# Wider buffering of the late gathered context rows beside the 'dots' projection, with the row deal and Hyena input edges rearranged to fit

A Trainium2 kernel in raw Bass, reviewed for correctness before it was run.

## The reference

~~~python
import math
import jax
import jax.numpy as jnp
from jax import lax
import numpy as np
D_MODEL = 1024
BATCH = 1
SEQ = 512
DEPTH = 2
GRID_W = 64
CTX_LEN = 256
EPS = 1e-6
RET_HEADS = 8
RET_DV = D_MODEL // RET_HEADS
RET_DK = RET_DV // 2
RET_CHUNK = 128
ROPE_BASE = 10000.0
CONF_WIDTH = D_MODEL // 2
CONF_TAPS = 31
HY_WIDTH = D_MODEL // 2
HY_ORDER = 2
HY_SHORT_TAPS = 3
HY_BANDS = 16
HY_EMB = 2 * HY_BANDS + 1
HY_HIDDEN = 64
HY_DECAY_SHORT_PCT = 0.3
HY_DECAY_LONG_PCT = 1.5
HY_DECAY_TARGET = 1e-2
PEER_HEADS = 8
PEER_NKEYS = 128
PEER_EXPERTS = PEER_NKEYS * PEER_NKEYS
PEER_DKEY = D_MODEL // PEER_HEADS
PEER_TOPK = 16
PEER_TOKEN_BLOCK = 128
N_BRANCH = 3
OFF_Q = 0
OFF_K = OFF_Q + RET_HEADS * RET_DK
OFF_V = OFF_K + RET_HEADS * RET_DK
OFF_G = OFF_V + RET_HEADS * RET_DV
OFF_CONF = OFF_G + RET_HEADS * RET_DV
OFF_HY = OFF_CONF + 2 * CONF_WIDTH
OFF_GATE = OFF_HY + (HY_ORDER + 1) * HY_WIDTH
IN_COLS = OFF_GATE + N_BRANCH * D_MODEL
kernel_name = "hybrid_retention_conformer_hyena_peer_dit"
def rms_norm(x, gain):
    xf = x.astype(jnp.float32)
    y = xf * lax.rsqrt(jnp.mean(xf * xf, axis=-1, keepdims=True) + EPS)
    return (y * gain.astype(jnp.float32)).astype(x.dtype)
def modulate(h, shift, scale):
    return h * (1 + scale) + shift
def adaln(cvec, w, b):
    m = (jax.nn.silu(cvec) @ w + b)[:, None, :]
    return jnp.split(m, 6, axis=-1)
def depthwise_conv(x, w, b):
    taps = w.shape[0]
    left = (taps - 1) // 2
    y = lax.conv_general_dilated(
        x, w[:, None, :].astype(x.dtype), window_strides=(1,),
        padding=[(left, taps - 1 - left)],
        dimension_numbers=('NWC', 'WIO', 'NWC'),
        feature_group_count=x.shape[-1])
    return y + b.astype(x.dtype)
def split_heads(a, d):
    return a.astype(jnp.float32).reshape(a.shape[0], a.shape[1], -1, d)
def grid_rope_angles(rows):
    rr, cc = jnp.meshgrid(jnp.arange(rows, dtype=jnp.float32),
                          jnp.arange(GRID_W, dtype=jnp.float32), indexing='ij')
    row = rr.reshape(-1)
    col = cc.reshape(-1)
    n_freq = RET_DK // 4
    inv = ROPE_BASE ** (-jnp.arange(n_freq, dtype=jnp.float32) / n_freq)
    ang = jnp.concatenate([row[:, None] * inv, col[:, None] * inv], axis=-1)
    return jnp.cos(ang), jnp.sin(ang)
def apply_rope(x, cos, sin):
    xp = x.reshape(x.shape[:-1] + (-1, 2))
    x0, x1 = xp[..., 0], xp[..., 1]
    c = cos[None, :, None, :]
    s = sin[None, :, None, :]
    return jnp.stack([x0 * c - x1 * s, x0 * s + x1 * c], axis=-1).reshape(x.shape)
def retention_chunkwise(q, k, v, log_g, s0):
    B, L, H, dk = q.shape
    dv = v.shape[-1]
    C = RET_CHUNK
    n = L // C
    qc = q.reshape(B, n, C, H, dk)
    kc = k.reshape(B, n, C, H, dk)
    vc = v.reshape(B, n, C, H, dv)
    idx = jnp.arange(C, dtype=jnp.float32)
    diff = idx[:, None] - idx[None, :]
    dmask = jnp.where(diff[None] >= 0,
                      jnp.exp(jnp.maximum(diff, 0.0)[None] * log_g[:, None, None]), 0.0)
    scores = jnp.einsum('bnihd,bnjhd->bnhij', qc, kc) * dmask
    intra = jnp.einsum('bnhij,bnjhe->bnihe', scores, vc)
    k_dec = kc * jnp.exp((C - 1 - idx)[:, None] * log_g[None, :])[:, :, None]
    chunk_kv = jnp.einsum('bnjhd,bnjhe->nbhde', k_dec, vc)
    g_chunk = jnp.exp(C * log_g)[None, :, None, None]
    def step(s, kv):
        return g_chunk * s + kv, s
    _, s_before = lax.scan(step, s0, chunk_kv)
    q_dec = qc * jnp.exp((idx + 1)[:, None] * log_g[None, :])[:, :, None]
    cross = jnp.einsum('bnihd,nbhde->bnihe', q_dec, s_before)
    return (intra + cross).reshape(B, L, H, dv)
def retention_final_states(k, v, log_g):
    L = k.shape[1]
    t = jnp.arange(L, dtype=jnp.float32)
    wf = jnp.exp((L - 1 - t)[:, None] * log_g[0][None, :])
    wb = jnp.exp(t[:, None] * log_g[1][None, :])
    s_f = jnp.einsum('blhd,lh,blhe->bhde', k, wf, v)
    s_b = jnp.einsum('blhd,lh,blhe->bhde', k, wb, v)
    return s_f, s_b
def bidir_retention(q, k, v, log_g, s0_f, s0_b):
    o_f = retention_chunkwise(q, k, v, log_g[0], s0_f)
    fl = lambda a: jnp.flip(a, axis=1)
    o_b = fl(retention_chunkwise(fl(q), fl(k), fl(v), log_g[1], s0_b))
    return o_f + o_b
def retention_branch(q, k, v, g, s0_f, s0_b, lp):
    o = bidir_retention(q, k, v, lp['log_g'], s0_f, s0_b)
    mu = jnp.mean(o, axis=-1, keepdims=True)
    var = jnp.mean(jnp.square(o - mu), axis=-1, keepdims=True)
    o = (o - mu) * lax.rsqrt(var + EPS)
    o = o.reshape(o.shape[0], o.shape[1], -1) * lp['ret_gn_g'].astype(jnp.float32)
    return (o.astype(g.dtype) * jax.nn.silu(g)) @ lp['w_br_ret']
def conformer_branch(pc, lp):
    a, b = jnp.split(pc, 2, axis=-1)
    h = depthwise_conv(a * jax.nn.sigmoid(b), lp['conf_dw_w'], lp['conf_dw_b'])
    hf = h.astype(jnp.float32)
    mu = jnp.mean(hf, axis=-1, keepdims=True)
    var = jnp.mean(jnp.square(hf - mu), axis=-1, keepdims=True)
    hn = (hf - mu) * lax.rsqrt(var + EPS) * lp['conf_ln_g'].astype(jnp.float32) + lp['conf_ln_b'].astype(jnp.float32)
    return jax.nn.silu(hn).astype(pc.dtype) @ lp['w_br_conf']
def hyena_filters(L, lp):
    f32 = jnp.float32
    t = jnp.arange(L, dtype=f32)
    t_norm = t / max(L - 1, 1)
    w_ang = 2.0 * math.pi * t / L
    bands = jnp.linspace(1e-4, HY_BANDS - 1, HY_BANDS, dtype=f32)
    feat = jnp.concatenate([t_norm[:, None], jnp.cos(w_ang[:, None] * bands),
                            -jnp.sin(w_ang[:, None] * bands)], axis=-1)
    freq = lp['hy_freq'].astype(f32)
    h = jnp.sin(freq * (feat @ lp['hy_w1'].astype(f32) + lp['hy_b1'].astype(f32)))
    h = jnp.sin(freq * (h @ lp['hy_w2'].astype(f32) + lp['hy_b2'].astype(f32)))
    h = (h @ lp['hy_w3'].astype(f32) + lp['hy_b3'].astype(f32)).reshape(L, HY_ORDER, 2, HY_WIDTH)
    deltas = jnp.abs(jnp.linspace(math.log(HY_DECAY_TARGET) / HY_DECAY_LONG_PCT,
                                  math.log(HY_DECAY_TARGET) / HY_DECAY_SHORT_PCT, HY_WIDTH, dtype=f32))
    window = jnp.exp(-t_norm[:, None] * deltas[None, :])
    h = h * window[:, None, None, :]
    h_fwd = h[:, :, 0]
    h_bwd = h[:, :, 1]
    taps = jnp.concatenate([h_fwd, jnp.zeros_like(h_fwd[:1]), jnp.flip(h_bwd[1:], axis=0)], axis=0)
    taps = taps * lax.rsqrt(jnp.sum(taps * taps, axis=0, keepdims=True) + EPS)
    return jnp.fft.rfft(taps, axis=0)
def hyena_branch(ph, filt_fft, lp):
    L = ph.shape[1]
    ph = depthwise_conv(ph, lp['hy_short_w'], lp['hy_short_b'])
    v, x1, x2 = jnp.split(ph, 3, axis=-1)
    z = v.astype(jnp.float32)
    bias = lp['hy_bias'].astype(jnp.float32)
    for o, gate in enumerate((x1, x2)):
        zf = jnp.fft.rfft(z, n=2 * L, axis=1)
        y = jnp.fft.irfft(zf * filt_fft[None, :, o, :], n=2 * L, axis=1)[:, :L]
        z = gate.astype(jnp.float32) * (y + z * bias[o])
    return z.astype(ph.dtype) @ lp['w_br_hy']
def mixer_block(p, s0_f, s0_b, rope, filt_fft, lp):
    q = split_heads(p[..., OFF_Q:OFF_K], RET_DK)
    k = split_heads(p[..., OFF_K:OFF_V], RET_DK) * RET_DK ** -0.5
    v = split_heads(p[..., OFF_V:OFF_G], RET_DV)
    if rope is not None:
        q = apply_rope(q, rope[0], rope[1])
        k = apply_rope(k, rope[0], rope[1])
    b_ret = retention_branch(q, k, v, p[..., OFF_G:OFF_CONF], s0_f, s0_b, lp)
    b_conf = conformer_branch(p[..., OFF_CONF:OFF_HY], lp)
    b_hy = hyena_branch(p[..., OFF_HY:OFF_GATE], filt_fft, lp)
    g_ret, g_conf, g_hy = jnp.split(jax.nn.sigmoid(p[..., OFF_GATE:]), N_BRANCH, axis=-1)
    return (g_ret * b_ret + g_conf * b_conf + g_hy * b_hy) @ lp['w_out']
def peer_ffn(h, w_q, sub_keys, u_tab, v_tab):
    B, L, D = h.shape
    T = B * L
    ht = h.reshape(T, D)
    q = (ht @ w_q).astype(jnp.float32).reshape(T, PEER_HEADS, 2, PEER_DKEY // 2)
    s = jnp.einsum('thpd,hpkd->thpk', q, sub_keys.astype(jnp.float32))
    s_top, i_top = lax.top_k(s, PEER_TOPK)
    cand_s = s_top[:, :, 0, :, None] + s_top[:, :, 1, None, :]
    cand_i = i_top[:, :, 0, :, None] * PEER_NKEYS + i_top[:, :, 1, None, :]
    best_s, best_j = lax.top_k(cand_s.reshape(T, PEER_HEADS, -1), PEER_TOPK)
    experts = jnp.take_along_axis(cand_i.reshape(T, PEER_HEADS, -1), best_j, axis=-1)
    gates = jax.nn.softmax(best_s, axis=-1)
    n_blk = T // PEER_TOKEN_BLOCK
    def expert_block(args):
        hb, eb, gb = args
        a = jnp.einsum('tkd,td->tk', u_tab[eb], hb)
        w = (jax.nn.gelu(a.astype(jnp.float32)) * gb).astype(hb.dtype)
        return jnp.einsum('tk,tkd->td', w, v_tab[eb])
    out = lax.map(expert_block, (ht.reshape(n_blk, PEER_TOKEN_BLOCK, D),
                                 experts.reshape(n_blk, PEER_TOKEN_BLOCK, -1),
                                 gates.reshape(n_blk, PEER_TOKEN_BLOCK, -1)))
    return out.reshape(B, L, D)
def setup_inputs(seed: int = 0) -> dict:
    key = jax.random.key(seed)
    ks = iter(jax.random.split(key, 40))
    def nrm(shape, scale):
        return jax.random.normal(next(ks), shape, jnp.float32) * scale
    D = D_MODEL
    hh = np.arange(RET_HEADS, dtype=np.float64)
    gamma0 = 1.0 - 2.0 ** (-5.0 - hh)
    base_logit = jnp.asarray(np.log(gamma0) - np.log1p(-gamma0), dtype=jnp.float32)
    return {
        'x': nrm((BATCH, SEQ, D), 1.0),
        'c': nrm((BATCH, D), 1.0),
        'ctx': nrm((BATCH, CTX_LEN, D), 1.0),
        'c_ctx': nrm((D,), 1.0),
        'ada_w': nrm((DEPTH, D, 6 * D), 0.5 * D ** -0.5),
        'ada_b': nrm((DEPTH, 6 * D), 0.02),
        'norm1_g': 1.0 + nrm((DEPTH, D), 0.02),
        'norm2_g': 1.0 + nrm((DEPTH, D), 0.02),
        'w_in': nrm((DEPTH, D, IN_COLS), D ** -0.5),
        'ret_decay_logit': base_logit + nrm((DEPTH, 2, RET_HEADS), 0.05),
        'ret_gn_g': 1.0 + nrm((DEPTH, RET_HEADS * RET_DV), 0.02),
        'w_br_ret': nrm((DEPTH, RET_HEADS * RET_DV, D), (RET_HEADS * RET_DV) ** -0.5),
        'conf_dw_w': nrm((DEPTH, CONF_TAPS, CONF_WIDTH), CONF_TAPS ** -0.5),
        'conf_dw_b': nrm((DEPTH, CONF_WIDTH), 0.02),
        'conf_ln_g': 1.0 + nrm((DEPTH, CONF_WIDTH), 0.02),
        'conf_ln_b': nrm((DEPTH, CONF_WIDTH), 0.02),
        'w_br_conf': nrm((DEPTH, CONF_WIDTH, D), CONF_WIDTH ** -0.5),
        'hy_short_w': nrm((DEPTH, HY_SHORT_TAPS, (HY_ORDER + 1) * HY_WIDTH), HY_SHORT_TAPS ** -0.5),
        'hy_short_b': nrm((DEPTH, (HY_ORDER + 1) * HY_WIDTH), 0.02),
        'hy_w1': nrm((DEPTH, HY_EMB, HY_HIDDEN), HY_EMB ** -0.5),
        'hy_b1': nrm((DEPTH, HY_HIDDEN), 0.02),
        'hy_freq': 1.0 + nrm((DEPTH, HY_HIDDEN), 0.1),
        'hy_w2': nrm((DEPTH, HY_HIDDEN, HY_HIDDEN), HY_HIDDEN ** -0.5),
        'hy_b2': nrm((DEPTH, HY_HIDDEN), 0.02),
        'hy_w3': nrm((DEPTH, HY_HIDDEN, 2 * HY_ORDER * HY_WIDTH), HY_HIDDEN ** -0.5),
        'hy_b3': nrm((DEPTH, 2 * HY_ORDER * HY_WIDTH), 0.02),
        'hy_bias': nrm((DEPTH, HY_ORDER, HY_WIDTH), 0.5),
        'w_br_hy': nrm((DEPTH, HY_WIDTH, D), HY_WIDTH ** -0.5),
        'w_out': nrm((DEPTH, D, D), D ** -0.5),
        'peer_wq': nrm((DEPTH, D, PEER_HEADS * PEER_DKEY), D ** -0.5),
        'peer_keys': nrm((DEPTH, PEER_HEADS, 2, PEER_NKEYS, PEER_DKEY // 2), (PEER_DKEY // 2) ** -0.5),
        'peer_u': nrm((DEPTH, PEER_EXPERTS, D), D ** -0.5),
        'peer_v': nrm((DEPTH, PEER_EXPERTS, D), 1.0),
        'final_g': 1.0 + nrm((D,), 0.02),
    }
def reference(x, c, ctx, c_ctx, ada_w, ada_b, norm1_g, norm2_g, w_in, ret_decay_logit, ret_gn_g,
              w_br_ret, conf_dw_w, conf_dw_b, conf_ln_g, conf_ln_b, w_br_conf, hy_short_w, hy_short_b,
              hy_w1, hy_b1, hy_freq, hy_w2, hy_b2, hy_w3, hy_b3, hy_bias, w_br_hy, w_out, peer_wq,
              peer_keys, peer_u, peer_v, final_g):
    L = x.shape[1]
    Lc = ctx.shape[1]
    ROWS = L // GRID_W
    rope = grid_rope_angles(ROWS)
    for l in range(DEPTH):
        last = l == DEPTH - 1
        lp = {
            'log_g': jax.nn.log_sigmoid(ret_decay_logit[l].astype(jnp.float32)),
            'ret_gn_g': ret_gn_g[l], 'w_br_ret': w_br_ret[l],
            'conf_dw_w': conf_dw_w[l], 'conf_dw_b': conf_dw_b[l],
            'conf_ln_g': conf_ln_g[l], 'conf_ln_b': conf_ln_b[l], 'w_br_conf': w_br_conf[l],
            'hy_short_w': hy_short_w[l], 'hy_short_b': hy_short_b[l],
            'hy_w1': hy_w1[l], 'hy_b1': hy_b1[l], 'hy_freq': hy_freq[l],
            'hy_w2': hy_w2[l], 'hy_b2': hy_b2[l], 'hy_w3': hy_w3[l], 'hy_b3': hy_b3[l],
            'hy_bias': hy_bias[l], 'w_br_hy': w_br_hy[l], 'w_out': w_out[l],
        }
        mod = adaln(c, ada_w[l], ada_b[l])
        mod_c = adaln(c_ctx[None, :], ada_w[l], ada_b[l])
        u_c = modulate(rms_norm(ctx, norm1_g[l]), mod_c[0], mod_c[1])
        if last:
            pk_c = u_c @ w_in[l][:, OFF_K:OFF_V]
            pv_c = u_c @ w_in[l][:, OFF_V:OFF_G]
        else:
            p_c = u_c @ w_in[l]
            pk_c = p_c[..., OFF_K:OFF_V]
            pv_c = p_c[..., OFF_V:OFF_G]
        s_f, s_b = retention_final_states(split_heads(pk_c, RET_DK) * RET_DK ** -0.5,
                                          split_heads(pv_c, RET_DV), lp['log_g'])
        u = modulate(rms_norm(x, norm1_g[l]), mod[0], mod[1])
        p = u @ w_in[l]
        x = x + mod[2] * mixer_block(p, s_f, s_b, rope, hyena_filters(L, lp), lp)
        x = x + mod[5] * peer_ffn(modulate(rms_norm(x, norm2_g[l]), mod[3], mod[4]),
                                  peer_wq[l], peer_keys[l], peer_u[l], peer_v[l])
        if not last:
            zero = jnp.zeros_like(s_f)
            ctx = ctx + mod_c[2] * mixer_block(p_c, zero, zero, None, hyena_filters(Lc, lp), lp)
            ctx = ctx + mod_c[5] * peer_ffn(modulate(rms_norm(ctx, norm2_g[l]), mod_c[3], mod_c[4]),
                                            peer_wq[l], peer_keys[l], peer_u[l], peer_v[l])
    return rms_norm(x, final_g)
_drawn_inputs = setup_inputs
def setup_inputs(seed=0):
    import zlib
    import numpy as np
    out = dict(_drawn_inputs(seed))
    spreads = {}
    factors = {'ret_gn_g': 3.674,
     'conf_dw_b': 2.823,
     'conf_ln_g': 3.759,
     'conf_ln_b': 3.597,
     'final_g': 2.863}
    for name, (base, spread) in spreads.items():
        noise = np.random.default_rng([zlib.crc32(name.encode()), seed]).standard_normal(out[name].shape)
        drawn = base * np.exp(spread * noise) if base else spread * noise
        out[name] = jnp.asarray(drawn.astype(out[name].dtype))
    for name, factor in factors.items():
        out[name] = (out[name] * factor).astype(out[name].dtype)
    return out
~~~

## The kernel before

This version passed the check below.

Parts that the change does not touch are left out, as marked.

~~~python
import math
from contextlib import ExitStack
import numpy as np
import concourse.bass as bass
from concourse import mybir
F32 = mybir.dt.float32
U32 = mybir.dt.uint32
F32R = mybir.dt.float32r
BF16 = mybir.dt.bfloat16
ALU = mybir.AluOpType
ACT = mybir.ActivationFunctionType
AX = mybir.AxisListType
ds = bass.ds
P = 128
D = 1024
KC = D // P
SEQ, CTX = 512, 256
DEPTH = 2
EPS = 1e-6
GRID_W = 64
HEADS, DK, DV = 8, 64, 128
TAPS, HALF = 31, 15
CW = HW = 512
CT4 = CW // P
EMB, HID = 33, 64
NK = 128
TOPK = 16
NMIX, NQ = 92, 8
LOW = -3.0e38
# ... lines 30 to 35 left out
NPAR = _at
class Count:
    def __init__(self, nc, stack, name):
        self.sem = stack.enter_context(nc.semaphore(name))
# ... lines 40 to 44 left out
def build(nc, xT, cT, ctxT, final_g, ada, mix, peer_u, peer_uv, peer_rows, peer_v, par, hw1, hw2, hw3, keys, k_mats, k_rope,
          k_dec, k_decc, k_feat_x, k_feat_c, k_win_x, k_win_c, k_dft_x, k_dft_c, out):
    stack = ExitStack()
    with stack:
        M0 = -(-(14208 + NPAR + 267) // 8) * 8
        kept = stack.enter_context(nc.sbuf_tensor("kept", [P, M0], F32))
        sb_at = nc.sbuf_base - 4 * M0
        arena = stack.enter_context(nc.sbuf_tensor("arena", [P, 53200 - M0], F32))
        ps = stack.enter_context(nc.psum_tensor("psum", [P, 8, 512], F32))
        spec_d = nc.dram_tensor("spec_scratch", (2, 2, P, 4 * 2 * 512), F32, kind="Internal").ap()
        gate_d = nc.dram_tensor("gate_scratch", (NK, P, SEQ), F32, kind="Internal").ap()
        ctx_rows_d = nc.dram_tensor("ctx_rows_scratch", (2, P, D), F32, kind="Internal").ap()
        ctx_ids_d = nc.dram_tensor("ctx_ids_scratch", (2, P, P), U32, kind="Internal").ap()
        ctx_gates_d = nc.dram_tensor("ctx_gates_scratch", (2, P, P), F32, kind="Internal").ap()
# ... lines 59 to 90 left out
        rows_free, dots_ready, gelu_ready = new("expert_rows_free"), new("dots_ready"), new("small_gelu_ready")
        ctx_in, ctx_free, ctx_gelu = new("ctx_slots_loaded"), new("ctx_rows_free"), new("ctx_gelu_ready")
        ctx_rows_in = [new(f"ctx_rows_loaded_{k}") for k in range(6)]
        short_begun = new("short_filter_begun")
# ... lines 95 to 104 left out
        def area(at, *shape):
            n = int(np.prod(shape))
            v = flat(at, n)
            if len(shape) == 2:
                v = v.rearrange("p (a b) -> p a b", b=shape[1])
            if len(shape) == 3:
                v = v.rearrange("p (a b c) -> p a b c", b=shape[1], c=shape[2])
            return v
        T_OF = {"X": SEQ, "C": CTX}
# ... lines 114 to 131 left out
        SEG = {"X": 0, "C": 1}
# ... lines 133 to 156 left out
        def load_ahead(eng, n):
            at, j = place[0] + 4, 0
            ahead = order[at:at + n]
            while j < len(ahead):
                kind, l, first = ahead[j]
                whole = 4
# ... lines 163 to 213 left out
            dve.wait_ge(block_hi.sem, block_hi.at(n + (k + 1)))
            dve.tensor_tensor(ring_lo[:, k % 4, :], ring[:, k % 4, :], hi2[:, k % 2, :].bitcast(F32), ALU.subtract)\
               .then_inc(block_lo.sem, 1)
        def skewed(eng, n, prepare, finish, begun, more):
            if not begun:
                prepare(0, 0)
            if n > 4:
                with eng.Fori(0, n // 4 - 1) as i:
                    for k in range(4):
                        prepare(4 * i, k + 1)
                        finish(i, k)
            for k in range(4):
                if k < 3 or more:
                    prepare(n - 4, k + 1)
                finish(n // 4 - 1, k)
        def skewed_after_norm(n, prepare, finish):
            for j in range(n):
                if 2 < j + 1 < n:
                    prepare(4 * ((j + 1) // 4), (j + 1) % 4)
                finish(j // 4, j % 4)
        def pe_split_block(pe, hi2, first, n0, j, k, x, T):
            pe.wait_ge(block_lo.sem, block_lo.at(j + (n0 + k + 1)))
            pe.wait_ge(bank_free.sem, bank_free.at(j + (first + k + 1)))
            for kc in range(KC):
                c = slice(kc * P, (kc + 1) * P)
                last = pe_products(pe, ps[:, k, 0:T], (hi2[:, k % 2, c], ring_lo[:, k, c]),
                                   (x[0][:, kc, :], x[1][:, kc, :]), kc == 0, kc == KC - 1)
            last.then_inc(blocks_done.sem, 1)
        def pe_split_linear(pe, hi2, first, n0, n, x, T):
            with pe.Fori(0, n // 4) as i:
                for k in range(4):
                    pe_split_block(pe, hi2, first, n0, 4 * i, k, x, T)
        def pe_linear_after_norm(pe, hi2, n, x, T):
            for j in range(2, n):
                pe_split_block(pe, hi2, 0, 0, 4 * (j // 4), j % 4, x, T)
        ctx_weight = area(M0 + 38312, P)
        ctx_id = area(M0 + 38160, P).bitcast(U32)
        ctx_gate = area(M0 + 38032, P)
        ctx_h = area(M0 + 37008, D)
        ctx_out = area(8192, D)
        FIRST_ROWS = 5
        NORM_ROWS = {"dots": 2, "adds": 3}
        LATE_ROWS = {"dots": 24, "adds": 32}
        first_bufs = [area(M0 + 12800 + 1024 * k, D) for k in range(3)] + [area(M0 + 16384 + 1024 * k, D) for k in range(2)]
        ring_bufs = [area(M0 + 20600 + 1024 * k, D) for k in range(6)]
        late_bufs = {"dots": [area(M0 + 18552 + 1024 * k, D) for k in range(2)],
                     "adds": [area(6144, D), area(7168, D)] + [area(M0 + 18552 + 1024 * k, D) for k in range(2)]}
        first_rows_in = [new(f"first_ctx_rows_loaded_{k}") for k in range(FIRST_ROWS)]
        late_rows_in = [new(f"late_ctx_rows_loaded_{k}") for k in range(4)]
        def ctx_place(kind, q):
            late = P - LATE_ROWS[kind]
            if q < FIRST_ROWS:
                return first_bufs[q], first_rows_in[q], 1
            if q < late:
                k = (q - FIRST_ROWS) % 6
                return ring_bufs[k], ctx_rows_in[k], (q - FIRST_ROWS) // 6 + 1
            n = len(late_bufs[kind])
            k = (q - late) % n
            return late_bufs[kind][k], late_rows_in[k], (q - late) // n + 1
        def gather_ctx(pool, kind, first, end):
            late = P - LATE_ROWS[kind]
            table = peer_v if kind == "adds" else peer_rows
            for q in range(first, end):
                to, landed, _ = ctx_place(kind, q)
                back = 6 if q < late else len(late_bufs[kind])
                if q - back >= (FIRST_ROWS if q < late else late):
                    pool.wait_ge(ctx_free.sem, ctx_free.at(q - back + 1))
                pool.indirect_dma_start(to, None, table, bass.IndirectOffsetOnAxis(ap=ctx_id[:, q:q + 1], axis=0))\
                    .then_inc(landed.sem, 16)
        def ctx_rows(dve, kind, first, end):
            for q in range(first, end):
                x, landed, turns = ctx_place(kind, q)
                dve.wait_ge(landed.sem, landed.at(16 * turns))
                if kind == "dots":
                    last = dve.tensor_tensor_reduce(x, x, ctx_h, 1.0, 0.0, ALU.mult, ALU.add, ctx_weight[:, q:q + 1])
                else:
                    dve.drain()
                    last = dve.scalar_tensor_tensor(ctx_out, x, ctx_weight[:, q:q + 1], ctx_out, ALU.mult, ALU.add)
                last.then_inc(ctx_free.sem, 1)
        def counted_ctx(kind):
            late = P - LATE_ROWS[kind]
            for c in first_rows_in:
                c.add(16)
            for k in range(6):
                ctx_rows_in[k].add(16 * len(range(k, late - FIRST_ROWS, 6)))
            for k in range(len(late_bufs[kind])):
                late_rows_in[k].add(16 * len(range(k, P - late, len(late_bufs[kind]))))
            ctx_free.add(P)
        filter_in = [new("filter_weights_loaded"), new("filter_window_loaded"), new("filter_dft_loaded")]
        cond_in, cond_silu, ada_begun = new("condition_loaded"), new("condition_sigmoid"), new("ada_operands_ready")
        par_in, logit_flipped, logit_raised = new("parameters_loaded"), new("logits_flipped"), new("logits_raised")
        hidden_made, hidden_reduced, hidden_sine = new("hidden_products_made"), new("hidden_reduced"), new("hidden_sines_ready")
        taps_made, taps_kept, taps_ready = new("tap_products_made"), new("tap_products_kept"), new("taps_ready")
        sq_ready, energy_added = new("tap_squares_ready"), new("tap_squares_added")
        table_done, table_kept = new("transforms_made"), new("transforms_scaled")
        spec_stored = new("spectra_stored")
        def load_filter_weights(dma, l):
            at = M0 + 33920
            dma.dma_start(pars, par[l]).then_inc(par_in.sem, 16)
            dma.dma_start(area(at, HID)[0:EMB, :], hw1[l]).then_inc(filter_in[0].sem, 16)
            dma.dma_start(area(at + 64, HID)[0:HID, :], hw2[l]).then_inc(filter_in[0].sem, 16)
        def load_filter_features(dma, s):
            T = T_OF[s]
            k_feat = k_feat_x if s == "X" else k_feat_c
            dma.dma_start(area(M0 + 36096 + (512 if s == "C" else 0), T)[0:EMB, :], k_feat).then_inc(filter_in[0].sem, 16)
        def load_filter_heads(dma, l):
            dma.dma_start(area(M0 + 34048, 2048)[0:HID + 1, :], hw3[l]).then_inc(filter_in[0].sem, 16)
        WIN_AT = {"X": M0 + 4224, "C": M0 + 18560}
        DFT_AT = {"X": M0 + 16512, "C": M0 + 20608}
        def load_filter_tables(dma, s):
            nt = T_OF[s] // P
            k_win, k_dft = (k_win_x, k_dft_x) if s == "X" else (k_win_c, k_dft_c)
            dma.dma_start(area(WIN_AT[s], nt * 1024), k_win).then_inc(filter_in[1].sem, 16)
            dma.dma_start(area(DFT_AT[s], nt * T_OF[s]), k_dft[0]).then_inc(filter_in[2].sem, 16)
        ADA_ROW, ADA_COL = 6, 7
        ada_rows = area(6144, 2, 256)
        ada_raw = area(7680, 96)
        ada_columns = ps[:, ADA_COL, 0:96]
        cs_fold = area(o + 265, 2)
        def pe_ada_half(pe, h):
            pair = 2 * (h % 2)
            for k in (pair, pair + 1):
                pe.wait_ge(loaded[k].sem, loaded[k].at(16 * (h // 2) + 16))
            if h >= 2:
                pe.wait_ge(rows_out.sem, rows_out.at(h - 1))
            for kc in range(KC):
                q = kc % 4
                last = pe.matmul(ps[32 * q:32 * q + 2, ADA_ROW, 256 * (h % 2):256 * (h % 2) + 256], cs[:, kc, :],
                                 ring[:, pair:pair + 2, kc * P:(kc + 1) * P], start=kc < 4, stop=kc >= 4)
# ... lines 343 to 424 left out
        def stage_filters(l, seqs):
            with_ada = l == 0
            MAGIC, TWO_PI = 12582912.0, 2.0 * math.pi
            HI = float(np.float32(6.28125))
            LO = TWO_PI - HI
# ... lines 430 to 434 left out
            mlp = par_of("mlp")
            ns = len(seqs)
            nt = {s: T_OF[s] // P for s in seqs}
            ne = {s: nt[s] // 2 for s in seqs}
# ... lines 439 to 456 left out
            with nc.Block() as block:
# ... lines 458 to 465 left out
                @block.gpsimd
                def _(pool):
                    for s in seqs:
                        pool.wait_ge(table_kept.sem, table_kept.at(turn_of[s] + 2 * nt[s]))
                        for o in range(2):
                            pool.dma_start(spec_d[SEG[s], o, :, 0:nt[s] * 1024], flat(a + 3072 + nt[s] * 1024 * o, nt[s] * 1024))\
                                .then_inc(spec_stored.sem, 16)
                @block.tensor
# ... lines 474 to 734 left out
        def stage_norm(s, norm, dst, rs):
            T = T_OF[s]
# ... lines 737 to 768 left out
        def stage_norm_split(s, norm, dst, rs, x, split, after_filters=False, beside=None):
            T = T_OF[s]
            hi, lo, hi2 = split
            with nc.Block() as block:
                if beside == "dots":
                    @block.sync
                    def _(sp):
# ... lines 776 to 779 left out
                if beside:
                    @block.gpsimd
                    def _(pool):
                        gather_ctx(pool, beside, 0, FIRST_ROWS + 3)
                        if after_filters:
                            pool.wait_ge(spec_stored.sem, spec_stored.at(0))
                        gather_ctx(pool, beside, FIRST_ROWS + 3, FIRST_ROWS + 6)
                @block.scalar
                def _(act):
# ... lines 789 to 805 left out
                def _(pe):
# ... lines 807 to 810 left out
                    def turn_ctx(t):
                        for kc in range(KC):
                            last = pe.transpose(ps[:, 2 + 2 * t + kc // 4, (kc % 4) * P:(kc % 4 + 1) * P], ht["C"][:, kc, P * t:P * t + P], ident)
                        last.then_inc(pe_b.sem, 1)
                    if beside == "dots":
                        turn_ctx(1)
                    for kc in range(KC):
                        pe.wait_ge(chunk_summed.sem, chunk_summed.at(kc + 1))
                        last = pe.matmul(ps[:, 7, 0:T], mean_d, dst[:, kc, :], start=kc == 0, stop=kc == KC - 1)
                    last.then_inc(pe_a.sem, 1)
                    if beside == "dots":
                        turn_ctx(0)
                    pe_again(pe, 6, 2 if beside == "dots" else 5 if s == "X" else 3)
                    pe.wait_ge(block_lo.sem, block_lo.at(2))
                    for kc in range(KC):
# ... lines 826 to 832 left out
                def _(dve):
                    def scaled(kc):
                        dve.tensor_tensor(x[:, kc, :], res[s][:, kc, :], rs, ALU.mult).then_inc(root_inverted.sem, 1)
                    if beside == "dots":
                        dve.wait_ge(pe_b.sem, pe_b.at(1))
                        dve.tensor_copy(ctx_h, ps[:, 4:6, :].rearrange("p a b -> p (a b)"))
# ... lines 839 to 854 left out
                    dve_rest_block(dve, hi2, 0, 2)
                    if beside == "dots":
                        dve.wait_ge(pe_b.sem, pe_b.at(2))
                        dve.tensor_copy(ctx_turned, ps[:, 2:4, :].rearrange("p a b -> p (a b)"))
            root_ready.add(1)
            pe_a.add(1)
            if beside == "dots":
                pe_b.add(2)
                store_done.add(64)
            for c in (chunk_summed, root_inverted, chunk_kept, chunk_split):
                c.add(KC)
        def places(s):
            T = T_OF[s]
            m = {"T": T, "nt": T // P}
            b = M0
            m["u"] = area(b, 8, T)
            m["qk"] = area(b + 4096, 8 * T)
            m["merged"] = area(b + 4096, 8, T)
            m["v"] = area(b + 8192, m["nt"], 1024)
            m["fwd"] = area(b + 8192, m["nt"], 2, T // 2)
            m["k_dft"] = k_dft_x if s == "X" else k_dft_c
            m["g"] = area(b + 12288, 8 * T)
            m["cp"] = area(b + 16384, 4, T + 2 * HALF)
            m["hc"] = area(b + 18552, 4, T)
            m["hp"] = area(b + 20600, 12, T + 2)
            m["hp_flat"] = flat(b + 20600, 6168)
            m["rest"] = r = b + 26768
            m["ret"] = b + 18552
            m["project_split"] = (split_tensor("pu_hi" + s, r, KC, T), split_tensor("pu_lo" + s, r + 4096, KC, T),
                                  split_tensor("p_ring_hi" + s, r + 8192, 2, 1024))
            m["merge_split"] = (split_tensor("mu_hi" + s, b + 8192, KC, T), split_tensor("mu_lo" + s, b + 12288, KC, T),
                                split_tensor("m_ring_hi" + s, b + 16384, 2, 1024))
            m["merged_split"] = (split_tensor("mo_hi" + s, b + 24696, KC, T), split_tensor("mo_lo" + s, b, KC, T))
            m["branch_split"] = (split_tensor("hc_hi" + s, r + 2048, 4, T), split_tensor("hc_lo" + s, b + 20600, 4, T),
                                 split_tensor("z_hi" + s, r + 4096, 4, T), split_tensor("z_lo" + s, b + 22648, 4, T))
            return m
        both = {s: places(s) for s in ("C", "X")}
        r = both["X"]["rest"]
        late_ctx = dict(both["C"], u=area(r, 8, CTX), qk=area(r + 8192, 8 * CTX), rest=r + 10240, v=area(M0 + 18552, 2, 1024),
                        project_split=(split_tensor("pu_hi_late", r + 2048, KC, CTX), split_tensor("pu_lo_late", r + 4096, KC, CTX),
                                       split_tensor("p_ring_hi_late", r + 6144, 2, 1024)))
        def stage_project(s, m, full, beside=None):
            T, nt = m["T"], m["nt"]
            n_qk = 8 if full else 4
            total = 44 if full else 12
            off = 0 if full else 4
            tmp = area(m["ret"], 4, T)
            qk, v, g = m["qk"], m["v"], m["g"]
            u_hi, u_lo, hi2 = m["project_split"]
            head_sum = lt[:, 3:5, 0:nt]
            deal = {"dots": [1, 2, 3, 3, 3, 2, 3, 3] + [5, 5, 5, 5, 4, 4, 4, 3] + [3, 3, 3, 3, 3, 2, 3, 3] + 8 * [3] + 12 * [2],
                    "adds": [1, 2, 3, 2, 3, 2, 3, 3] + [4, 5, 4, 5, 4, 4, 4, 3] + [3, 2, 3, 2, 3, 2, 3, 2]
                    + [3, 3, 2, 3, 3, 3, 2, 2] + 8 * [3] + [2, 2, 2, 2]}.get(beside, [])
            with nc.Block() as block:
                @block.sync
                def _(sp):
                    if beside == "dots":
                        sp.dma_start(ctx_rows_d[0], ctx_turned).then_inc(store_done.sem, 16)
                    load_ahead(sp, total)
                if beside:
                    assert sum(deal) + NORM_ROWS[beside] == P and sum(deal[32:]) == LATE_ROWS[beside]
                    @block.gpsimd
                    def _(pool):
                        late = P - LATE_ROWS[beside]
                        gather_ctx(pool, beside, FIRST_ROWS + 6, late)
                        pool.wait_ge(bank_free.sem, bank_free.at(32 + 4))
                        gather_ctx(pool, beside, late, P)
                @block.tensor
                def _(pe):
                    pe_linear_after_norm(pe, hi2, n_qk, (u_hi, u_lo), T)
                    with pe.Fori(0, 2) as i:
                        for k in range(4):
                            pe.wait_ge(loaded[k].sem, loaded[k].at(16 * i + (4 * n_qk + 16)))
                            pe.wait_ge(bank_free.sem, bank_free.at(4 * i + (n_qk + k + 1)))
                            for tt in range(nt):
                                for kc in range(KC):
                                    last = pe.matmul(ps[:, k, tt * P:(tt + 1) * P], m["u"][:, kc, tt * P:(tt + 1) * P],
                                                     ring[:, k, kc * P:(kc + 1) * P], start=kc == 0, stop=kc == KC - 1)
                            last.then_inc(blocks_done.sem, 1)
                    if full:
                        pe_split_linear(pe, hi2, 16, 8, 28, (u_hi, u_lo), T)
                @block.scalar
                def _(act):
                    def rounder(first, n0):
                        return lambda j, k: act_round_block(act, hi2, j + first, n0, k)
                    def sigmoid(first):
                        def finish(i, k):
                            act.wait_ge(blocks_done.sem, blocks_done.at(4 * i + (first + k + 1)))
                            act.wait_ge(bank_free.sem, bank_free.at(4 * i + (first + k + 1)))
                            act.activation(tmp[:, k, :], ps[:, k, 0:T], ACT.Sigmoid).then_inc(gate_ready.sem, 1)
                        return finish
                    def nothing(i, k):
                        pass
                    if beside:
                        for k in range(3, 8):
                            act_round_block(act, hi2, 0, 0, k)
                        if beside == "dots":
                            act.wait_ge(store_done.sem, store_done.at(16))
                        for k in range(2):
# ... lines 954 to 969 left out
                def _(dve):
                    def rest(n0):
                        return lambda j, k: dve_rest_block(dve, hi2, j + n0, k)
                    def keep_qk(i, k):
                        dve.wait_ge(blocks_done.sem, blocks_done.at(4 * i + (k + 1)))
                        dve.tensor_copy(qk[:, ds(4 * T * i + (off + k) * T, T)], ps[:, k, 0:T]).then_inc(bank_free.sem, 1)
                    def keep_v(i, k):
                        dve.wait_ge(blocks_done.sem, blocks_done.at(4 * i + (n_qk + k + 1)))
                        x = ps[:, k, 0:T].rearrange("p (a b) -> p a b", b=P)
                        dve.tensor_reduce(head_sum[:, k % 2], x, AX.X, ALU.add)
                        dve.drain()
                        dve.scalar_tensor_tensor(v[:, :, ds(4 * P * i + k * P, P)], head_sum[:, k % 2].unsqueeze(2).broadcast_to([P, nt, P]),
                                                 -1.0 / DV, x, ALU.mult, ALU.add).then_inc(bank_free.sem, 1)
                    def keep_g(i, k):
                        dve.wait_ge(gate_ready.sem, gate_ready.at(4 * i + (k + 1)))
                        dve.tensor_tensor(g[:, ds(4 * T * i + k * T, T)], ps[:, k, 0:T], tmp[:, k, :], ALU.mult)\
                           .then_inc(bank_free.sem, 1)
                    cp_flat = m["cp"].rearrange("p a b -> p (a b)")
                    cstep = T + 2 * HALF
                    def keep_glu(i, k):
                        if k % 2:
                            dve.wait_ge(gate_ready.sem, gate_ready.at(2 * i + (8 + (k + 1) // 2)))
                            dve.tensor_tensor(cp_flat[:, ds(2 * cstep * i + (k // 2) * cstep + HALF, T)],
                                              ps[:, k - 1, 0:T], tmp[:, k, :], ALU.mult).then_inc(bank_free.sem, 2)
                    hp_flat = m["hp"].rearrange("p a b -> p (a b)")
                    hstep = T + 2
                    def keep_hp(i, k):
                        dve.wait_ge(blocks_done.sem, blocks_done.at(4 * i + (32 + k + 1)))
                        dve.tensor_copy(hp_flat[:, ds(4 * hstep * i + k * hstep + 1, T)], ps[:, k, 0:T]).then_inc(bank_free.sem, 1)
                    def edges(x, width):
                        dve.memset(x[:, :, 0:width], 0.0)
                        dve.memset(x[:, :, width + T:], 0.0)
                    def blocks_with_rows():
                        at = NORM_ROWS[beside]
                        for j in range(44):
                            n = j % 4
                            if j < 8:
                                keep_qk(j // 4, n)
                            elif j < 16:
                                keep_v(j // 4 - 2, n)
                            elif j < 24:
                                keep_g(j // 4 - 4, n)
                            elif j < 32:
                                keep_glu(j // 4 - 6, n)
                            else:
                                keep_hp(j // 4 - 8, n)
                            first = min(deal[j], 1)
                            ctx_rows(dve, beside, at, at + first)
                            if 1 <= j < 6:
                                dve_rest_block(dve, hi2, 0, j + 2)
                            elif 14 <= j < 42:
                                dve_rest_block(dve, hi2, 8, j - 14)
                            ctx_rows(dve, beside, at + first, at + deal[j])
                            at += deal[j]
                            if j == 23:
                                edges(m["cp"], HALF)
                            if j == 31:
                                dve.drain()
                                edges(m["hp"], 1)
                    if beside:
                        blocks_with_rows()
                    else:
                        skewed_after_norm(n_qk, rest(0), keep_qk)
                        with dve.Fori(0, 2) as i:
                            for k in range(4):
                                keep_v(i, k)
                    if full and not beside:
                        edges(m["cp"], HALF)
                        skewed(dve, 8, rest(8), keep_g, False, True)
                        skewed(dve, 8, rest(16), keep_glu, True, True)
                        dve.drain()
                        edges(m["hp"], 1)
                        skewed(dve, 12, rest(24), keep_hp, True, False)
                    if s == "C":
                        dve.drain()
                        dve.tensor_copy(ctx_k, qk[:, 4 * T:8 * T].rearrange("p (a b) -> p a b", b=T))
                        dve.tensor_copy(ctx_v, v)
            if full:
                gate_ready.add(12)
            if beside:
                counted_ctx(beside)
            if beside == "dots":
                store_done.add(16)
            block_hi.add(total - 8)
            block_lo.add(total - 8)
            streamed(total, total)
        def stage_retention(s, m):
            T, nt = m["T"], m["nt"]
            tiles = [("own", j) for j in range(nt)] + ([("ctx", j) for j in range(2)] if s == "X" else [])
            NJ = len(tiles)
            PAIRS = HEADS // 2
            SCORE, OUT, VAR, SPREAD = (0, 1, 2, 3), (4, 5), 6, 7
            a = m["rest"]
            lag, decc = area(a, 896), area(a + 896, 2, 640)
            a += 2176
            tables = [[area(a + 1536 * (2 * n + h), 896) for h in range(2)] for n in range(2)]
            tables_c = [[area(a + 1536 * (2 * n + h) + 896, 640) for h in range(2)] for n in range(2)]
            a += 6144
            prob = [[area(a + 512 * (2 * n + h), T) for h in range(2)] for n in range(2)]
            a += 2048
            back_c = [area(a, 640), area(m["ret"] + 1024, 640)]
# ... lines 1071 to 1077 left out
            SC = DK ** -0.5
            gn = par_of("gn")
            if s == "X":
                EXPONENTS, COMPLETE, ROOT = {1: (0, 1)}, {3: (0,), 4: (1,)}, (2, 5)
                SPREADS, NORMS = {j: (j - 2,) for j in range(2, 6)}, {j: (j - 3,) for j in range(3, 6)}
            else:
                EXPONENTS, COMPLETE, ROOT = {0: (0, 1)}, {1: (0, 1)}, (3, 0)
                SPREADS, NORMS = {1: (0, 1, 2, 3)}, {}
            ROPE_FIRST = 3
# ... lines 1087 to 1091 left out
            with nc.Block() as block:
# ... lines 1093 to 1100 left out
                def _(act):
# ... lines 1102 to 1115 left out
                    def square(c, h):
# ... lines 1117 to 1119 left out
                        if c > 0:
                            act.wait_ge(var_ready.sem, var_ready.at(2 * c))
                        elif s == "X":
                            act.wait_ge(roped.sem, roped.at(8))
                        act.activation(sq[h], ps[:, OUT[h], 0:T], ACT.Square).then_inc(squared.sem, 1)
# ... lines 1125 to 1335 left out
        def stage_conformer(s, m):
            T = m["T"]
# ... lines 1338 to 1349 left out
            with nc.Block() as block:
# ... lines 1351 to 1381 left out
                def _(act):
# ... lines 1383 to 1386 left out
                    for c in range(12):
                        last = act.activation(hs[:, c, :], m["hp"][:, c, 0:T], ACT.Identity, scale=short_w[:, c:c + 1],
                                              bias=short_b[:, c:c + 1])
                    last.then_inc(short_begun.sem, 1)
# ... lines 1391 to 1402 left out
                def _(dve):
# ... lines 1404 to 1414 left out
                    def short_tap(tap):
                        for c in range(12):
                            dve.scalar_tensor_tensor(hs[:, c, :], m["hp"][:, c, tap:tap + T], short_w[:, tap * 12 + c:tap * 12 + c + 1],
                                                     hs[:, c, :], ALU.mult, ALU.add)
                    for c in range(CT4):
# ... lines 1420 to 1452 left out
        def stage_hyena(s, m):
# ... lines 1454 to 1470 left out
            with nc.Block() as block:
# ... lines 1472 to 1556 left out
                def _(dve):
                    def combine(u, k):
# ... lines 1559 to 1584 left out
                        if k == ne - 1:
                            last.then_inc(dve_c.sem, 1)
                        elif u == 1:
                            last.then_inc(spectrum_read.sem, 1)
                    def finish(u):
# ... lines 1590 to 1618 left out
        def stage_merge_out(s, m):
            T = m["T"]
            OUT = 24
# ... lines 1622 to 1628 left out
            with nc.Block() as block:
# ... lines 1630 to 1633 left out
                def _(pe):
                    def merge_block(i, n):
# ... lines 1636 to 1638 left out
                        def product(bank, x, first):
                            for j in range(len(x[0])):
                                if n == 0:
                                    pe.wait_ge(u_chunk_split.sem, u_chunk_split.at(j + 1))
                                at = slice((first + j) * P, (first + j + 1) * P)
                                last = pe_products(pe, ps[:, bank, 0:T], [v[:, at] for v in w], [v[j] for v in x],
                                                   j == 0, j == len(x[0]) - 1)
                            return last
                        def chunks(hi, lo):
# ... lines 1648 to 1754 left out
        def stage_query(s, split, evacuate, l):
            T = T_OF[s]
# ... lines 1757 to 1778 left out
        def mixer(l, s):
            m = both[s]
            beside = None if s == "C" else "dots" if l < DEPTH - 1 else "adds"
            stage_norm_split(s, 0, m["u"], area(M0 + 8192, T_OF[s]), area(M0 + 8704, KC, T_OF[s]), m["project_split"],
                             s == "C" or l > 0, beside)
            stage_project(s, m, True, beside)
            if beside == "adds":
                stage_merge_ctx()
                stage_norm_split("C", 0, late_ctx["u"], area(late_ctx["rest"], CTX), area(M0 + 18552, KC, CTX),
# ... lines 1788 to 1793 left out
        TOK = SEQ + CTX
# ... lines 1795 to 1799 left out
        DENSE = 3
        TD = DENSE * P
        HALVED = 1
        TD_OF = [TD if l != HALVED else TD - P // 2 for l in range(DEPTH)]
# ... lines 1804 to 1814 left out
        def stage_select(l, s, with_ada):
            T = T_OF[s]
            dense = DENSE if s == "X" else 0
            gathered = [3] if s == "X" else [0, 1]
            nt = dense + len(gathered)
            CHUNKS = 32
            top = area(small + 1024, 8, 2, TOPK)
# ... lines 1822 to 1833 left out
            PAIRS = 7 * TOPK
# ... lines 1835 to 2174 left out
        def stage_split(l):
            two = l != HALVED
            T = TD_OF[l]
# ... lines 2178 to 2242 left out
        def stage_experts(l):
            halved = l == HALVED
            T = TD_OF[l]
            NBUF = 6 if halved else 4
            PER = 4
# ... lines 2248 to 2253 left out
            def walk(eng, step):
                round_slots = len(slots_of(0)) + len(slots_of(1)) + len(slots_of(2)) + len(slots_of(3))
                for k in range(PER):
                    step(0, k, 0)
# ... lines 2258 to 2266 left out
            with nc.Block() as block:
# ... lines 2268 to 2298 left out
                @block.gpsimd
                def _(pool):
                    for q in range(NK * 3 // 2 if halved else NK * 2):
                        if q >= NBUF:
                            pool.wait_ge(rows_free.sem, rows_free.at(q - NBUF + 1))
                        at = ids[:, q:q + 1] if halved else row_id[q % 2][:, q // 2:q // 2 + 1]
                        pool.indirect_dma_start(rows[q % NBUF], None, peer_uv, bass.IndirectOffsetOnAxis(ap=at, axis=0))\
                            .then_inc(rows_in[q % NBUF].sem, 16)
                @block.tensor
# ... lines 2308 to 2389 left out
                def _(dve):
# ... lines 2391 to 2405 left out
                    def rest_w(b, k):
                        dve.wait_ge(w_rounded.sem, w_rounded.at(b + (k + 1)))
                        dve.tensor_tensor(w_parts[:, k % 2, TD:TD + T], w[:, k % 2, 0:T], w_parts[:, k % 2, 0:T].bitcast(F32), ALU.subtract)\
                           .then_inc(w_ready.sem, 1)
                    def dots(b, k):
                        for g, q in enumerate(slots_of(k)):
                            sem = rows_in[q % NBUF]
# ... lines 2413 to 2417 left out
                    def add_rows(b, k, at):
                        dve.wait_ge(gelu_ready.sem, gelu_ready.at(b + (k + 1)))
                        first, n = slots_of(k)[0], len(slots_of(k))
                        dve.tensor_tensor(slot_w[:, first:first + n], slot_g[:, first:first + n], gates[:, ds(at + first, n)], ALU.mult)
                        dve.drain()
# ... lines 2423 to 2425 left out
                    def step(b, k, at):
                        if at_most(b, k, NK - 1):
                            weigh(b, k + 1)
                        dots(b, k)
                        if at_most(b, k, NK - 1):
                            rest_w(b, k + 1)
# ... lines 2432 to 2454 left out
        def stage_merge_experts(l):
# ... lines 2456 to 2458 left out
            with nc.Block() as block:
# ... lines 2460 to 2488 left out
                def _(dve):
                    for n, (s, tiles) in enumerate(parts):
                        for kc in range(KC):
                            dve.wait_ge(pe_a.sem, pe_a.at(KC * n + kc + 1))
                            x = res[s][:, kc, 0:P * len(tiles)]
                            dve.scalar_tensor_tensor(x, ps[:, kc, 0:P * len(tiles)], mod[:, 40 + kc, SEG[s]:SEG[s] + 1], x,
                                                     ALU.mult, ALU.add).then_inc(dve_a.sem, 1)
                    if l < DEPTH - 1:
                        dve.tensor_copy(late_gate, mod[:, 40:48, SEG["C"]])
            act_a.add(DENSE)
            pe_a.add(KC * len(parts))
            dve_a.add(KC * len(parts))
        def stage_merge_ctx():
            with nc.Block() as block:
# ... lines 2503 to 2513 left out
        def choose(l, s):
            stage_norm_split(s, 1, ht[s], area(small, T_OF[s]), area(M0 + 16384, KC, T_OF[s]), query_split[s])
            def keep(dve, i, k):
                T = T_OF[s]
# ... lines 2518 to 2549 left out
def _constants():
# ... lines 2551 to 2568 left out
    for s, L in (("x", SEQ), ("c", CTX)):
# ... lines 2570 to 2582 left out
        tab = np.stack([np.cos(ph), -np.sin(ph)], 1)[:, :, 0:L // 2]
        back = np.stack([tab[0::2], tab[1::2]]).transpose(3, 0, 2, 1)
        got["dft_" + s] = np.stack([tab[halves].reshape(L // P, P, L).transpose(1, 0, 2).reshape(P, -1),
                                    back.reshape(L // P // 2, P, 2 * L).transpose(1, 0, 2).reshape(P, -1)]).astype(f)
    return got
def kernel(x, c, ctx, c_ctx, ada_w, ada_b, norm1_g, norm2_g, w_in, ret_decay_logit, ret_gn_g, w_br_ret, conf_dw_w,
# ... lines 2589 to 2592 left out
    A = np.asarray
# ... lines 2594 to 2639 left out
    args = {n: nc.dram_tensor("in_" + n, a.shape, mybir.dt.from_np(a.dtype), kind="ExternalInput").ap()
            for n, a in arrays.items()}
    out = nc.dram_tensor("out_0", (P, KC * SEQ), F32, kind="ExternalOutput").ap()
# ... lines 2643 to 2647 left out
~~~

## The change

While the main sequence is projected, GpSimd gathers context expert rows and VectorE takes their dot products. The late rows had only two buffers, because the six ring buffers give way to the Hyena input `hp`. The change lends ring buffers 4 and 5 to the first 16 late rows, whose place in `hp` is filled last, and falls back to two buffers for the last six. `LATE_ROWS` and `deal` are retuned, and each `hp` row gets its zero edges just before it is written.

~~~diff
--- before.py
+++ after.py
@@ -252,12 +252,13 @@
         ctx_h = area(M0 + 37008, D)
         ctx_out = area(8192, D)
         FIRST_ROWS = 5
         NORM_ROWS = {"dots": 2, "adds": 3}
-        LATE_ROWS = {"dots": 24, "adds": 32}
+        LATE_ROWS = {"dots": 22, "adds": 32}
+        WIDE = 16
         first_bufs = [area(M0 + 12800 + 1024 * k, D) for k in range(3)] + [area(M0 + 16384 + 1024 * k, D) for k in range(2)]
         ring_bufs = [area(M0 + 20600 + 1024 * k, D) for k in range(6)]
-        late_bufs = {"dots": [area(M0 + 18552 + 1024 * k, D) for k in range(2)],
+        late_bufs = {"dots": [area(M0 + 18552 + 1024 * k, D) for k in range(2)] + ring_bufs[4:6],
                      "adds": [area(6144, D), area(7168, D)] + [area(M0 + 18552 + 1024 * k, D) for k in range(2)]}
         first_rows_in = [new(f"first_ctx_rows_loaded_{k}") for k in range(FIRST_ROWS)]
         late_rows_in = [new(f"late_ctx_rows_loaded_{k}") for k in range(4)]
         def ctx_place(kind, q):
@@ -266,19 +267,22 @@
                 return first_bufs[q], first_rows_in[q], 1
             if q < late:
                 k = (q - FIRST_ROWS) % 6
                 return ring_bufs[k], ctx_rows_in[k], (q - FIRST_ROWS) // 6 + 1
-            n = len(late_bufs[kind])
-            k = (q - late) % n
-            return late_bufs[kind][k], late_rows_in[k], (q - late) // n + 1
+            n = q - late
+            if kind == "dots" and n >= WIDE:
+                return late_bufs[kind][n % 2], late_rows_in[n % 2], WIDE // 4 + (n - WIDE) // 2 + 1
+            return late_bufs[kind][n % 4], late_rows_in[n % 4], n // 4 + 1
         def gather_ctx(pool, kind, first, end):
             late = P - LATE_ROWS[kind]
             table = peer_v if kind == "adds" else peer_rows
             for q in range(first, end):
                 to, landed, _ = ctx_place(kind, q)
-                back = 6 if q < late else len(late_bufs[kind])
+                back = 6 if q < late else 2 if kind == "dots" and q - late >= WIDE + 2 else 4
                 if q - back >= (FIRST_ROWS if q < late else late):
                     pool.wait_ge(ctx_free.sem, ctx_free.at(q - back + 1))
+                elif kind == "dots" and q == late + 2:
+                    pool.wait_ge(ctx_free.sem, ctx_free.at(late))
                 pool.indirect_dma_start(to, None, table, bass.IndirectOffsetOnAxis(ap=ctx_id[:, q:q + 1], axis=0))\
                     .then_inc(landed.sem, 16)
         def ctx_rows(dve, kind, first, end):
             for q in range(first, end):
@@ -295,10 +299,11 @@
             for c in first_rows_in:
                 c.add(16)
             for k in range(6):
                 ctx_rows_in[k].add(16 * len(range(k, late - FIRST_ROWS, 6)))
-            for k in range(len(late_bufs[kind])):
-                late_rows_in[k].add(16 * len(range(k, P - late, len(late_bufs[kind]))))
+            for k in range(4):
+                uses = [n for n in range(P - late) if n % (2 if kind == "dots" and n >= WIDE else 4) == k]
+                late_rows_in[k].add(16 * len(uses))
             ctx_free.add(P)
         filter_in = [new("filter_weights_loaded"), new("filter_window_loaded"), new("filter_dft_loaded")]
         cond_in, cond_silu, ada_begun = new("condition_loaded"), new("condition_sigmoid"), new("ada_operands_ready")
         par_in, logit_flipped, logit_raised = new("parameters_loaded"), new("logits_flipped"), new("logits_raised")
@@ -901,9 +906,10 @@
             tmp = area(m["ret"], 4, T)
             qk, v, g = m["qk"], m["v"], m["g"]
             u_hi, u_lo, hi2 = m["project_split"]
             head_sum = lt[:, 3:5, 0:nt]
-            deal = {"dots": [1, 2, 3, 3, 3, 2, 3, 3] + [5, 5, 5, 5, 4, 4, 4, 3] + [3, 3, 3, 3, 3, 2, 3, 3] + 8 * [3] + 12 * [2],
+            deal = {"dots": [1, 2, 3, 3, 3, 2, 3, 3] + [5, 5, 5, 5, 5, 4, 4, 4] + [3, 3, 3, 3, 3, 2, 3, 3] + 8 * [3]
+                    + [3, 2, 3, 2, 3, 2, 3] + [1, 1, 1, 1, 0],
                     "adds": [1, 2, 3, 2, 3, 2, 3, 3] + [4, 5, 4, 5, 4, 4, 4, 3] + [3, 2, 3, 2, 3, 2, 3, 2]
                     + [3, 3, 2, 3, 3, 3, 2, 2] + 8 * [3] + [2, 2, 2, 2]}.get(beside, [])
             with nc.Block() as block:
                 @block.sync
@@ -1011,8 +1017,10 @@
                                 keep_g(j // 4 - 4, n)
                             elif j < 32:
                                 keep_glu(j // 4 - 6, n)
                             else:
+                                if beside == "dots":
+                                    edges(m["hp"][:, j - 32:j - 31, :], 1)
                                 keep_hp(j // 4 - 8, n)
                             first = min(deal[j], 1)
                             ctx_rows(dve, beside, at, at + first)
                             if 1 <= j < 6:
@@ -1024,8 +1032,9 @@
                             if j == 23:
                                 edges(m["cp"], HALF)
                             if j == 31:
                                 dve.drain()
+                            if j == 31 and beside == "adds":
                                 edges(m["hp"], 1)
                     if beside:
                         blocks_with_rows()
                     else:
~~~

## The check

The check is the build for the chip, then a run in the instruction-level simulator with its race detector on. The run must end, and the outputs must be finite and agree with the reference within bounds. The ways it can end:

A. it passes
B. a data race: two accesses to the same memory (SBUF, PSUM or DRAM) that nothing orders, a PSUM bank conflict among them
C. a semaphore race: a wait that different increments can meet, or an increment or clear that is not ordered with a wait and can change what the wait sees
D. deadlock or hang: instructions wait on each other for ever, whether the build finds the cycle, the simulator stops, or the run times out
E. NaN or inf turns up in an output or on the way
F. wrong values: finite, but they differ from the reference by more than the check allows
G. a read of memory that was never written or still holds another tile's data, or an access out of bounds
H. the build refuses the kernel: no space, an operand or instruction that the hardware rules do not allow, or a check of the builder such as low-precision accumulation
I. the chip stops the program with an error

## The review, before the run

**Deal.** The groups of `deal["dots"]` sum to 20 + 37 + 23 + 24 = 104 for j < 32, then 18 + 4 = 22. With `NORM_ROWS` 2 this gives late = 106 and 128 rows in all, so both asserts hold. The list has 44 entries.

**Landing semaphores.** For n < 16 the turns are n//4 + 1, that is 1 to 4. For n = 16..21 they are 5, 5, 6, 6, 7, 7 on buffers 0 and 1. `counted_ctx` counts 7, 7, 4, 4 uses, which matches. Each buffer has one DMA in flight. The "adds" path keeps four buffers and back = 4. Safe.

**Gather reuse.** Row n = 16 waits for row 12, n = 17 for 13, n = 18 for 16; each is the buffer's previous user. Row 105 uses ring buffer 4 ((105 − 5) % 6 = 4) and row 100 uses buffer 5. The new wait `ctx_free.at(late)` at `q == late + 2` covers both before n = 2 and n = 3 are issued. Late buffers 0 and 1 lie over `tmp`, still guarded by `bank_free.at(32 + 4)`. Safe.

**Deadlock.** VectorE needs n = 17 at j = 38 and row 13 finished at j = 37. It needs n = 18 after `keep_hp` at j = 39 and row 16 finished at j = 38. No cycle.

**Values, shapes and coverage.** The `hp` edge slice is a legal [P, 1, 1] memset. All 12 rows get both edges, and the edges no longer go in before gathers that would overwrite them. Dot products are independent, so numerics do not change.

**Ring buffers 4 and 5 against `hp`.** This place deserves the least trust. Offsets are relative to M0:
- Ring buffer 4 is 24696..25719 and buffer 5 is 25720..26743.
- `hp` row c starts at 20600 + 514c, so row 7 is 24198..24711. It shares 16 floats with buffer 4: 15 data columns and the right edge.
- Rows 8 to 11 lie over the rest of both buffers.

Late rows fall as follows: j = 36 takes n = 10..12, j = 37 takes 13 and 14, j = 38 takes 15..17, j = 39 takes 18. Buffer 4's last user is n = 14. Its `tensor_tensor_reduce(x, x, ctx_h, ...)` writes the whole buffer as its elementwise output. Program order then reaches row 7 at j = 39, with `edges(m["hp"][:, j - 32:j - 31, :], 1)` and `keep_hp`. Both write bytes that n = 14 wrote.

Possible orderings between the two:
- No `dve.drain()` is visible after the one at j = 31. `keep_hp`, `edges` and the "dots" branch of `ctx_rows` have none, nor do the visible lines of `dve_rest_block`.
- Landing of n = 17 proves only `ctx_free` ≥ late + 14, so rows through n = 13.
- `keep_hp` at j = 39 waits for block 39. That block needs `block_lo` from the rest step at j = 37, which comes after n = 13 but before n = 14. The edge memset precedes even this wait.
- Landing of n = 18 would prove rows through n = 16, but it is awaited after row 7 is written.

So n = 14's write and row 7's writes are ordered only by VectorE program order. From j = 40 the landing of n = 18 orders the rest.

The Trainium skill's VectorE page says consecutive Vector instructions are not a visibility fence; its measurements are of read-after-write, and this is write-after-write. The code treats such hazards as real. The previous version put a drain between the last ring row and the first write to `hp`, and `keep_v` alternates `head_sum[:, k % 2]` to avoid same-engine reuse. The new late use of buffer 4 has no equivalent. A detector that demands completion order inside an engine reports a race at j = 39. One that accepts in-order writes of one engine passes the kernel, since the values come out right.

Chances: A 0.33, B 0.59, C 0.02, D 0.02, E 0.005, F 0.015, G 0.01, H 0.01, I 0.00.

Forecast: B.

## The result

The version failed with a data race.

~~~text
RaceCondition: Single-core race (core 0)
WRITE(arena) without proper synchronization with prior op WRITE(arena) which is DVE instruction #1306, but this WRITE is only synchronized with DVE instructions through #1304.
Prior Instruction I-7080 : DVE TENSOR_TENSOR_REDUCE wait:S[late_ctx_rows_loaded_2]>=64 out=[dt.float32@arena_set+24696:[[38440, 128], [1, 1024]], dt.float32@arena_set+38432:[[38440, 128], [1, 1]]] in=[dt.float32@arena_set+24696:[[38440, 128], [1, 1024]], dt.float32@arena_set+37008:[[38440, 128], [1, 1024]], 0, 1] isa_opcode=174 verify=True op_name=TENSOR_TENSOR_REDUCE rd1_en=True subdim=0 shape=CustomDveShape.TTSS imm2=0.0 row=1 perf_max=0 stateful=False 
Current Instruction I-7094 : DVE Memset out=[dt.float32@arena_set+24711:[[38440, 128], [1, 1]]] mode=Const constant=0 
~~~

## The repair

A later version passed the same check. Against the failing version:

~~~diff
--- before.py
+++ after.py
@@ -1013,18 +1013,19 @@
                                 keep_qk(j // 4, n)
                             elif j < 16:
                                 keep_v(j // 4 - 2, n)
                             elif j < 24:
                                 keep_g(j // 4 - 4, n)
                             elif j < 32:
                                 keep_glu(j // 4 - 6, n)
                             else:
                                 if beside == "dots":
+                                    dve.drain()
                                     edges(m["hp"][:, j - 32:j - 31, :], 1)
                                 keep_hp(j // 4 - 8, n)
                             first = min(deal[j], 1)
                             ctx_rows(dve, beside, at, at + first)
                             if 1 <= j < 6:
                                 dve_rest_block(dve, hi2, 0, j + 2)
                             elif 14 <= j < 42:
                                 dve_rest_block(dve, hi2, 8, j - 14)
                             ctx_rows(dve, beside, at + first, at + deal[j])
~~~

## Why

The fault is a write after write on VectorE in the space where ring buffer 4 and row 7 of `hp` overlap. The change lends that buffer to late rows, `+ ring_bufs[4:6]`, and moves the edges into the loop with `edges(m["hp"][:, j - 32:j - 31, :], 1)`. The only drain between rows and `hp` writes stays at `if j == 31:`.

**The two instructions.**
- The prior one waits for `late_ctx_rows_loaded_2` to reach 64, which is the fourth landing on late buffer 2. That is n = 14, since 14 % 4 = 2 and 14 // 4 + 1 = 4.
- Its accumulator output at 38432 is `ctx_weight` column 120 (38312 + 120), and late = 106, so this is n = 14 again. `tensor_tensor_reduce(x, x, ctx_h, ...)` writes its whole elementwise output over 24696..25719.
- The current one is a memset of one column at 24711. Row 7 of `hp` starts at 20600 + 7 × 514 = 24198, so its right edge is 24198 + 513 = 24711. `j - 32` is 7 at j = 39.

**The order.** From `[3, 2, 3, 2, 3, 2, 3] + [1, 1, 1, 1, 0]`, j = 37 handles n = 13, then a rest block, then n = 14. j = 38 handles n = 15 to 17. At j = 39 the edges come first.

The newest evidence VectorE has waited for by then is the landing of n = 17. Its gather waited on `ctx_free.at(q - back + 1)` with back = 4, which proves the rows through n = 13. The rest block and n = 14 follow n = 13. This fits the message: synchronised through #1304, while the prior write is #1306. That #1304 is n = 13 is inferred from this order.

The version before the change had no such case. Its late buffers in the "dots" case lay at 18552..20599, below `hp`, and every ring row was finished before the drain at j = 31.

**The repair.** The added `dve.drain()` before the edges, on each trip with j of 32 or more in the "dots" case, makes every earlier VectorE instruction finish before the edges and `keep_hp`. It gives a real completion order, so it cures the hazard rather than hiding it. It is the only line in the repair.

By the count, of the twelve added drains the one at j = 39 alone is enough. Rows 0 to 6 lie below 24198 and do not meet buffers 4 and 5. From j = 40 the landing of n = 18, awaited at j = 39, already proves the rows through n = 16. A single drain at j = 39 should therefore suffice; not run.

**Not settled.** `keep_hp` at j = 39 writes 24199..24710 and shares 15 columns with buffer 4. Its wait for block 39 reaches back only to the rest block of j = 37, so it looks equally unordered. The tool stopped at the memset, so no run shows this. The cost of the twelve drains is not shown either.

## On a chip

Harm on a chip is unlikely but not excluded. By the code, several VectorE instructions stand between the two writes (n = 15 to 17 among them), and the Trainium skill's page on VectorE perf modes says that after each op the next does not start until the pipe has emptied, though one that is not held starts earlier and the gap is no visibility fence, and that one intervening op removed the stale reads it measured. Those measurements are of read-after-write, and nothing shown measures this write-after-write on silicon.

## The review in hindsight

The review was right and named the exact place. The deciding step was to lay `hp` rows over the ring buffers and notice that row 7 (24198..24711) ends 16 columns inside buffer 4, so that the first conflict comes at j = 39, one trip before the landing of n = 18 would order it. Setting "Landing of n = 17 proves only `ctx_free` ≥ late + 14" beside the place of n = 14 at the end of j = 37 gave the same gap that the tool reports.

Its statement that the edges call and `keep_hp` "write bytes that n = 14 wrote" holds: of the two edge memsets the right one, at 24711, does so, as its count of "15 data columns and the right edge" says. The left one, at 24198, lies below buffer 4. The 0.33 left on a pass came from doubt whether the detector accepts program order within one engine. The earlier version's `dve.drain()` at j = 31, before `edges(m["hp"], 1)`, had pointed to the stricter rule, as the review itself noted.

## What to carry to other kernels

When a buffer's life is extended past an existing drain, list every later access to the same bytes and ask which wait or drain proves that the last user has finished. Program order on one engine did not satisfy the race detector here, even for write after write and with other instructions in between. Compute overlaps to the column, because a row that mostly lies elsewhere can reach a few elements into a lent buffer and conflict one trip earlier than the rest. A semaphore that returns through another engine proves the first engine's earlier work finished only as far as the waits reach that the other engine made before it issued the instruction or DMA that raises the semaphore.
